# A change to a kernel

A Trainium2 kernel in Tile for eight cores. Each change is traced through the code before it is run; then its result is given, and at the end why.

## The inputs

From the reference program:

~~~python
D_MODEL = 1024
BATCH = 1
SEQ = 2048
DEPTH = 2
HEAD_DIM = 64
ATTN_WIDTH = D_MODEL
N_Q_HEADS = ATTN_WIDTH // HEAD_DIM
N_KV_HEADS = N_Q_HEADS // 4
Q_PER_KV = N_Q_HEADS // N_KV_HEADS
KV_WIDTH = N_KV_HEADS * HEAD_DIM
WINDOW = 128
ATTN_BLOCK = 128
D_INNER = D_MODEL
SSM_HEAD_DIM = 64
N_SSM_HEADS = D_INNER // SSM_HEAD_DIM
N_SSM_GROUPS = 2
SSM_HEADS_PER_GROUP = N_SSM_HEADS // N_SSM_GROUPS
D_STATE = 128
CONV_WIDTH = 4
CHUNK = 128
CONV_CH = D_INNER + 2 * N_SSM_GROUPS * D_STATE
MIX_WIDTH = ATTN_WIDTH + D_INNER
IN_SPLITS = tuple(int(s) for s in np.cumsum([ATTN_WIDTH, KV_WIDTH, KV_WIDTH, ATTN_WIDTH, D_INNER, CONV_CH]))
IN_WIDTH = IN_SPLITS[-1] + N_SSM_HEADS
DEEPNORM_ALPHA = (2.0 * DEPTH) ** 0.25
DEEPNORM_BETA = (8.0 * DEPTH) ** -0.25
LN_EPS = 1e-5
RMS_EPS = 1e-5
kernel_name = "hybrid_swa_sink_ssd_deepnorm"
_drawn_inputs = setup_float32
def setup_float32(seed: int = 0) -> dict:
    key = jax.random.key(0)
    ks = jax.random.split(key, 12)
    f32 = jnp.float32
    x = jax.random.normal(ks[0], (BATCH, SEQ, D_MODEL), f32)
    w_in = jax.random.normal(ks[1], (DEPTH, D_MODEL, IN_WIDTH), f32) * D_MODEL ** -0.5
    conv_w = jax.random.normal(ks[2], (DEPTH, CONV_WIDTH, CONV_CH), f32) * CONV_WIDTH ** -0.5
    conv_b = jax.random.normal(ks[3], (DEPTH, CONV_CH), f32) * 0.02
    dt0 = jnp.exp(jax.random.uniform(ks[4], (DEPTH, N_SSM_HEADS), f32) * (jnp.log(0.1) - jnp.log(0.001)) + jnp.log(0.001))
    dt_bias = dt0 + jnp.log(-jnp.expm1(-dt0))
    a_log = jnp.log(jax.random.uniform(ks[5], (DEPTH, N_SSM_HEADS), f32, 1.0, 16.0))
    d_skip = 1.0 + 0.1 * jax.random.normal(ks[6], (DEPTH, N_SSM_HEADS), f32)
    ssm_norm_w = 1.0 + 0.02 * jax.random.normal(ks[7], (DEPTH, D_INNER), f32)
    sinks = jax.random.normal(ks[8], (DEPTH, N_Q_HEADS), f32)
    w_out = jax.random.normal(ks[9], (DEPTH, MIX_WIDTH, D_MODEL), f32) * (MIX_WIDTH ** -0.5 * DEEPNORM_BETA)
    ln_g = 1.0 + 0.02 * jax.random.normal(ks[10], (DEPTH, D_MODEL), f32)
    ln_b = 0.02 * jax.random.normal(ks[11], (DEPTH, D_MODEL), f32)
    return {"x": x, "w_in": w_in, "conv_w": conv_w, "conv_b": conv_b, "dt_bias": dt_bias,
            "a_log": a_log, "d_skip": d_skip, "ssm_norm_w": ssm_norm_w, "sinks": sinks,
            "w_out": w_out, "ln_g": ln_g, "ln_b": ln_b}
def setup_float32(seed=0):
    import zlib
    import numpy as np
    out = dict(_drawn_inputs(seed))
    spreads = {}
    factors = {'conv_b': 5.864, 'ssm_norm_w': 8.0, 'sinks': 67.087}
    for name, (base, spread) in spreads.items():
        noise = np.random.default_rng([zlib.crc32(name.encode()), seed]).standard_normal(out[name].shape)
        drawn = base * np.exp(spread * noise) if base else spread * noise
        out[name] = __import__('jax').numpy.asarray(drawn.astype(out[name].dtype))
    for name, factor in factors.items():
        out[name] = (out[name] * factor).astype(out[name].dtype)
    return out
def setup_inputs():
    return {k: jnp.asarray(v).astype(jnp.bfloat16) for k, v in setup_float32(0).items()}
~~~

## The kernel

This version passes the check below.

~~~python
import numpy as np
import ml_dtypes
import concourse.bass as bass
import concourse.tile as tile
from concourse import mybir
from concourse.libnrt import PhysicalAddress, get_dma_mask_from_physical, logical_to_physical_core_id
F32 = mybir.dt.float32
BF16 = mybir.dt.bfloat16
U8 = mybir.dt.uint8
ALU = mybir.AluOpType
ACTF = mybir.ActivationFunctionType
AX = mybir.AxisListType
GROUPS = [list(range(8))]
ALPHA = (2.0 * 2) ** 0.25
NBUF = 8
MANUAL = {mybir.EngineType.PE, mybir.EngineType.DVE}
def input_shard_spec():
    return {}
def _constants():
    p = np.arange(128)
    bf = ml_dtypes.bfloat16
    r, c = p[:, None], p[None, :]
    le = (r <= c).astype(np.float32)
    gt = (r > c).astype(np.float32)
    cbf = np.zeros((128, 512), bf)
    cbf[:, 0:128] = np.eye(128).astype(bf)
    cbf[:, 128:256] = le.astype(bf)
    cbf[:, 256:384] = gt.astype(bf)
    mask = np.broadcast_to((c <= r)[:, None, :], (128, 2, 128)).astype(np.uint8).reshape(128, 256)
    cbf[:, 384:512] = np.ascontiguousarray(mask).view(bf)
    cf = np.concatenate([((r - c) % 128).astype(np.float32), le, gt, np.ones((128, 128), np.float32)], 1)
    core = np.zeros((8, 128, 8), np.float32)
    for k in range(8):
        core[k, :, 0] = 0.0 if k == 0 else 1.0
        core[k, :, 4] = 1.0e30 if k == 0 else 0.0
        for t in range(3):
            if k > 0:
                core[k, 3 * (k - 1) + t, 1 + t] = 1.0
    return {"cbf": cbf, "cf": cf, "core": core}
def kernel(tc, ins, outs):
    nc = tc.nc
    V, S, G, T, SY = nc.vector, nc.scalar, nc.gpsimd, nc.tensor, nc.sync
    cons = {k: nc.inline_tensor(v, name="c_" + k) for k, v in _constants().items()}
    x, w_in, w_out = ins["x"], ins["w_in"], ins["w_out"]
    out = outs[0]
    from contextlib import ExitStack
    with ExitStack() as st:
        cp = st.enter_context(tc.sbuf_pool(name="const", bufs=1))
        wp = st.enter_context(tc.sbuf_pool(name="wts", bufs=NBUF))
        lp = st.enter_context(tc.sbuf_pool(name="layer", bufs=1))
        sp = st.enter_context(tc.sbuf_pool(name="work", bufs=2))
        pmm = st.enter_context(tc.psum_pool(name="pmm", bufs=4))
        psS = st.enter_context(tc.psum_pool(name="psS", bufs=1))
        ptp = st.enter_context(tc.psum_pool(name="ptp", bufs=2))
        pid_s = SY.partition_id()
        pid_g = G.partition_id()
        def mm_tile():
            return pmm.tile([128, 512], F32, name="mm", tag="mm")
        def tp_tile():
            return ptp.tile([128, 1024], BF16, name="tp", tag="tp")
        xtok = [lp.tile([128, 1024], BF16, name=f"xtok{b}", tag=f"xtok{b}") for b in range(2)]
        for b in range(2):
            SY.dma_start(out=xtok[b][:], in_=x[0, bass.ds(pid_s * 256 + 128 * b, 128), :])
        cbf = cp.tile([128, 512], BF16, name="cbf")
        S.dma_start(out=cbf[:], in_=cons["cbf"][:, :])
        cf = cp.tile([128, 512], F32, name="cf")
        S.dma_start(out=cf[:], in_=cons["cf"][:, :])
        dist = cf[:, 0:128]
        ident, le_b, gt_b = cbf[:, 0:128], cbf[:, 128:256], cbf[:, 256:384]
        mask_u8 = cbf[:, 384:512].bitcast(U8).rearrange("p (a t) -> p a t", a=2)
        WCH = []
        orders = ((1024, 0, 512, 4608, 3584, 4096, 2560, 3072, 1536, 2048),
                  (1024, 2560, 3072, 0, 512, 4608, 3584, 4096, 1536, 2048))
        for l in range(2):
            WCH += [(l, c) for c in orders[l]] + [(l, -1 - r) for r in range(4)]
        wtile = {}
        wnext = [0]
        def load_next(parts=1, after=None):
            i = wnext[0]
            if i >= len(WCH):
                return
            wnext[0] += 1
            l, c0 = WCH[i]
            if c0 >= 0:
                t = wp.tile([128, 8, 512], BF16, name="w", tag="w")
                src = w_in[l, :, c0:c0 + 512].rearrange("(k p) c -> p k c", p=128)
                if after is not None:
                    G.tensor_copy(t[0:1, 0, 0:1], after)
                n = 8 // parts
                for q in range(parts):
                    SY.dma_start(out=t[:, q * n:(q + 1) * n, :], in_=src[:, q * n:(q + 1) * n, :])
            else:
                r0 = (-1 - c0) * 512
                t = wp.tile([128, 4, 1024], BF16, name="w", tag="w")
                SY.dma_start(out=t[:], in_=w_out[l, r0:r0 + 512, :].rearrange("(c p) m -> p c m", p=128))
            wtile[(l, c0)] = t
        load_next(4)
        halo24 = lp.tile([3, 1024], BF16, name="halo3", tag="halo0")
        SY.dma_start(out=halo24[:], in_=x[0, bass.ds((pid_s * 256 + 2045) % 2048, 3), :])
        core = cp.tile([128, 8], F32, name="core")
        SY.dma_start(out=core[:], in_=cons["core"][bass.ds(pid_s, 1), :, :].rearrange("o p t -> (o p) t"))
        load_next(2)
        vrA = cp.tile([120, 128], BF16, name="vrA")
        G.dma_start(out=vrA[0:96, :], in_=ins["conv_w"].rearrange("l k (c p) -> (l k c) p", p=128))
        wdt2 = cp.tile([128, 2, 8, 16], BF16, name="wdt2")
        G.dma_start(out=wdt2[:, 0], in_=w_in[0, :, 5120:5136].rearrange("(k p) c -> p k c", p=128))
        b4 = cp.tile([128, 4, 32], BF16, name="b4")
        for i, nm in enumerate(("dt_bias", "a_log", "d_skip", "sinks")):
            G.dma_start(out=b4[:, i, :], in_=ins[nm].rearrange("l h -> (l h)").partition_broadcast(128))
        def load_brow(l):
            t = lp.tile([1, 1536], BF16, name="brow", tag="brow")
            G.dma_start(out=t[:], in_=ins["conv_b"][l].rearrange("(o c) -> o c", o=1))
            V.tensor_scalar(t[:], t[:], 0.5, None, ALU.mult)
            return t
        brow = load_brow(0)
        for _ in range(2):
            load_next()
        vrB = cp.tile([16, 128], BF16, name="vrB")
        G.dma_start(out=vrB[0:8, :], in_=ins["ln_g"][0].rearrange("(c p) -> c p", p=128))
        G.dma_start(out=vrB[8:16, :], in_=ins["ln_b"][0].rearrange("(c p) -> c p", p=128))
        def build_diag(l):
            d = lp.tile([128, 48, 128], BF16, name="diag", tag="diag")
            for t0, t1 in ((8, 12), (0, 8)):
                for k in range(4):
                    G.affine_select(out=d[:, k * 12 + t0:k * 12 + t1, :],
                                    in_=cwb[:, l * 48 + k * 12 + t0:l * 48 + k * 12 + t1].unsqueeze(2)
                                    .to_broadcast([128, t1 - t0, 128]),
                                    compare_op=ALU.is_equal, fill=0.0, base=0, pattern=[[0, t1 - t0], [-1, 128]],
                                    channel_multiplier=1)
            return d
        def open_exchange(l):
            kvall = lp.tile([128, 8, 512], BF16, name="kvall", tag="kvall")
            stin = lp.tile([128, 8, 132], BF16, name="stin", tag="stin")
            prev = lp.tile([128, 8, 128], BF16, name="prev", tag="prev")
            outs_ = [kvall, stin, prev]
            if l == 0:
                outs_.append(lp.tile([24, 1024], BF16, name="halo_n", tag="halo1"))
            cm = tc.collective(replica_groups=GROUPS, shared_outs=[t[:] for t in outs_], sems=len(outs_))
            return cm, cm.__enter__(), outs_
        def exchange(cc, i, dst, src, **how):
            inc = cc.remote_dma_broadcast_einops(dst[:], src, remote_sem=cc.sems[i], **how)
            cc.wait_inc(cc.sems[i], inc, acquire=[dst[:]])
        def send_to_root(cc, i, dst, src):
            for arm in tc.SwitchCoreId([mybir.EngineType.Pool], n=256):
                rank = arm.logical % 8
                phys = [logical_to_physical_core_id(arm.logical - rank + q, arm.node_id_4) for q in range(8)]
                root = PhysicalAddress.from_phys(phys[0])
                cc.remote_dma(dst[:, rank, :], src, remote_sem=cc.sems[i], pid=root.pnc, routing_id=root.rid,
                              dma_engine_mask=get_dma_mask_from_physical(arm.pa.phys, phys[0]))
                if rank == 0:
                    total = sum(get_dma_mask_from_physical(p, phys[0]).bit_count() for p in phys)
                    cc.wait_inc(cc.sems[i], total, acquire=[dst[:]])
        def v_project(l, xT, vsb, b):
            wkv = wtile[(l, 1024)]
            ps = mm_tile()
            for k in range(8):
                T.matmul(ps[:, 0:256], lhsT=xT[:, k, 4 + 128 * b:132 + 128 * b],
                         rhs=wkv[:, k, 256:512], start=k == 0, stop=k == 7)
            S.copy(vsb[:, b, :], ps[:, 0:256])
        def k_project(l, xT, kT, kTs):
            wkv = wtile[(l, 1024)]
            for kp in range(2):
                ps = mm_tile()
                for k in range(8):
                    T.matmul(ps[:, :256], lhsT=wkv[:, k, kp * 128:(kp + 1) * 128], rhs=xT[:, k, 4:260],
                             start=k == 0, stop=k == 7)
                V.tensor_copy(kT[:, kp, :], ps[:, :256])
                S.copy(kTs[64:128, kp, :], ps[0:64, :256])
                S.copy(kTs[0:64, kp, :], ps[64:128, :256])
        def zs_project(l, xT, gzs, b, n):
            wz = wtile[(l, 2560 + 512 * n)]
            ps = mm_tile()
            for k in range(8):
                T.matmul(ps[:], lhsT=xT[:, k, 4 + 128 * b:132 + 128 * b], rhs=wz[:, k, :],
                         start=k == 0, stop=k == 7)
            th = sp.tile([128, 512], BF16, name="th5", tag="b1", bufs=4)
            S.activation(th[:], ps[:], ACTF.Tanh, scale=0.5)
            V.scalar_tensor_tensor(gzs[:, b, n * 512:(n + 1) * 512], th[:], 1.0, ps[:], ALU.add, ALU.mult)
        region = st.enter_context(tc.manual_schedule(engines=MANUAL))
        ones = cp.tile([1, 256], BF16, name="ones")
        V.memset(ones[:], 1.0)
        warm = cp.tile([1, 8], F32, name="warm")
        S.activation(warm[:], ones[:, 0:8], ACTF.Exp)
        xT = lp.tile([128, 8, 260], BF16, name="xT", tag="xT")
        for b in range(2):
            tp = tp_tile()
            for k in range(8):
                T.transpose(tp[:, k * 128:(k + 1) * 128], xtok[b][:, k * 128:(k + 1) * 128], ident)
            tv = tp[:].rearrange("p (k t) -> p k t", k=8)
            if b == 0:
                V.tensor_copy(xT[:, :, 4:132], tv)
            else:
                S.copy(xT[:, :, 132:260], tv)
        cm, cc, ex_outs = open_exchange(0)
        for l in range(2):
            last = l == 1
            def bcd(nm, tag):
                t = lp.tile([128, 1024], BF16, name=tag, tag=tag)
                G.dma_start(out=t[:], in_=ins[nm][l].partition_broadcast(128))
                return t
            def bch(ap):
                return ap.unsqueeze(2).to_broadcast([128, 16, 64])
            def bc8(ap):
                return ap.unsqueeze(2).to_broadcast([128, 8, 64])
            def bc2(ap):
                return ap.unsqueeze(1).to_broadcast([128, 2, 16])
            kT = lp.tile([128, 2, 256], BF16, name="kT", tag="kT")
            kTs = lp.tile([128, 2, 256], BF16, name="kTs", tag="kTs")
            vsb = lp.tile([128, 2, 256], BF16, name="vsb", tag="vsb")
            gzs = lp.tile([128, 2, 1024], BF16, name="gzs", tag="gzs")
            if l == 0:
                v_project(l, xT, vsb, 0)
            else:
                v_project(l, xT, vsb, 0)
                zs_project(l, xT, gzs, 0, 0)
                zs_project(l, xT, gzs, 0, 1)
                ln_T_prev(1)
            k_project(l, xT, kT, kTs)
            v_project(l, xT, vsb, 1)
            load_next()
            if l == 0:
                tp = tp_tile()
                T.transpose(tp[:, :96], vrA[0:96, :], ident[:96, :96])
                cwb = cp.tile([128, 96], BF16, name="cwb")
                V.tensor_scalar(cwb[:], tp[:, :96], 0.5, None, ALU.mult)
                diag = build_diag(0)
                bigrow = cp.tile([1, 256], BF16, name="bigrow")
                V.tensor_scalar(bigrow[:], ones[:], core[0:1, 4:5], None, ALU.mult)
                sel = cp.tile([24, 3], BF16, name="sel")
                V.tensor_copy(sel[:], core[0:24, 1:4])
                flag = core[:, 0:1]
                sel3 = cp.tile([3, 3], BF16, name="sel3")
                V.tensor_scalar(sel3[:], ident[0:3, 0:3], core[0:3, 0:1], None, ALU.mult)
                bf = cp.tile([128, 4, 2, 16], F32, name="bf")
                V.tensor_copy(bf[:].rearrange("p a l h -> p (a l h)"), b4[:].rearrange("p a h -> p (a h)"))
                ae = cp.tile([128, 2, 16], F32, name="ae")
                S.activation(ae[:], bf[:, 1], ACTF.Exp)
                V.tensor_scalar(ae[:], ae[:], -1.0, None, ALU.mult)
                nsink = cp.tile([128, 2, 16], F32, name="nsink")
                V.tensor_scalar(nsink[:], bf[:, 3], -1.0, None, ALU.mult)
                dcol = cp.tile([128, 2, 8], F32, name="dcol")
                for a in range(2):
                    V.tensor_copy(dcol[64 * a:64 * a + 64], bf[64 * a:64 * a + 64, 2].rearrange(
                        "p l (k a) -> p l k a", a=2)[:, :, :, a])
                neghalf = cp.tile([128, 2], F32, name="neghalf")
                V.memset(neghalf[:], -0.5)
                alibi = lp.tile([128, 16, 128], F32, name="alibi", tag="alibi")
                for h in range(16):
                    V.tensor_scalar(alibi[:, h, :], dist, float(2.0 ** (-8.0 * (h + 1) / 16)), None, ALU.mult)
                G.dma_start(out=wdt2[:, 1], in_=w_in[1, :, 5120:5136].rearrange("(k p) c -> p k c", p=128))
                tp = tp_tile()
                T.transpose(tp[:, :16], vrB[:], ident[:16, :16])
                lnc = cp.tile([128, 16], F32, name="lnc")
                V.tensor_copy(lnc[:], tp[:, :16])
            if l == 1:
                cm, cc, ex_outs = open_exchange(l)
            kvall, stin, prev = ex_outs[:3]
            hm = lp.tile([128, 512], BF16, name="hm", tag="hm")
            G.tensor_copy(hm[:, 256:512], vsb[:, 1, :])
            G.tensor_copy(hm[:, 0:256].rearrange("p (a t) -> p a t", a=2), kT[:, :, 128:256])
            exchange(cc, 0, kvall, hm[:], repeat="R p f -> S p R f")
            if l == 0:
                for _ in range(NBUF - 4):
                    load_next(1, hm[0:1, 0:1])
            if l == 1:
                diag = build_diag(1)
                brow = load_brow(1)
            wnb, lng, lnb = bcd("ssm_norm_w", "wnb"), bcd("ln_g", "lng"), bcd("ln_b", "lnb")
            diagD = lp.tile([128, 8, 128], BF16, name="diagD", tag="diagD")
            G.affine_select(out=diagD[:], in_=dcol[:, l, :].unsqueeze(2).to_broadcast([128, 8, 128]),
                            compare_op=ALU.is_equal, fill=0.0, base=0, pattern=[[0, 8], [-1, 128]],
                            channel_multiplier=1)
            wdt = wdt2[:, l]
            pd = mm_tile()
            for b in range(2):
                for k in range(8):
                    T.matmul(pd[:, b * 16:b * 16 + 16], lhsT=xT[:, k, 4 + 128 * b:132 + 128 * b], rhs=wdt[:, k, :],
                             start=k == 0, stop=k == 7)
            u = sp.tile([128, 2, 16], F32, name="u", bufs=1)
            V.tensor_tensor(u[:], pd[:, 0:32].rearrange("p (b h) -> p b h", b=2), bc2(bf[:, 0, l, :]), ALU.add)
            e1 = sp.tile([128, 2, 16], F32, name="e1", bufs=1)
            V.scalar_tensor_tensor(e1[:], u[:], -1.0, u[:], ALU.mult, ALU.min)
            S.activation(e1[:], e1[:], ACTF.Exp)
            S.activation(e1[:], e1[:], ACTF.Ln, bias=1.0)
            dt = lp.tile([128, 2, 16], F32, name="dt", tag="dt")
            V.scalar_tensor_tensor(dt[:], u[:], 0.0, e1[:], ALU.max, ALU.add)
            dA = lp.tile([128, 2, 16], F32, name="dA", tag="dA")
            V.tensor_tensor(dA[:], dt[:], bc2(ae[:, l, :]), ALU.mult)
            dAb = lp.tile([128, 2, 16], BF16, name="dAb", tag="dAb")
            V.tensor_copy(dAb[:], dA[:])
            ex = lp.tile([128, 3, 2, 16], F32, name="ex", tag="ex")
            ecs, dte, cdec = ex[:, 0], ex[:, 1], ex[:, 2]
            dd0 = lp.tile([128, 16], F32, name="dd0", tag="dd0")
            def cumsums():
                pc = mm_tile()
                for i in range(3):
                    T.matmul(pc[:, i * 32:(i + 1) * 32], lhsT=cf[:, 128 + i * 128:256 + i * 128],
                             rhs=dA[:].rearrange("p b h -> p (b h)"), start=True, stop=True)
                S.activation(ex[:].rearrange("p a b h -> p (a b h)"), pc[:, 0:96], ACTF.Exp)
                V.tensor_tensor(dd0[:], dte[:, 0, :], cdec[:, 1, :], ALU.mult)
            def halo_cols():
                ph = mm_tile()
                for k in range(8):
                    T.matmul(ph[:, k * 3:(k + 1) * 3], lhsT=halo24[:, k * 128:(k + 1) * 128], rhs=sel[:] if l > 0 else sel3[:],
                             start=True, stop=True)
                if l == 0:
                    V.tensor_copy(xT[:, :, 1:4], ph[:, 0:24].rearrange("p (k t) -> p k t", k=8))
                else:
                    fb = sp.tile([128, 8], F32, name="fb", bufs=1)
                    V.tensor_scalar(fb[:], lnc[:, 8:16], flag, None, ALU.mult)
                    for k in range(8):
                        V.tensor_scalar(xT[:, k, 1:4], ph[:, k * 3:(k + 1) * 3], lnc[:, k:k + 1],
                                        fb[:, k:k + 1], ALU.mult, ALU.add)
            xsT = lp.tile([128, 8, 256], BF16, name="xsT", tag="xsT")
            bcT = lp.tile([128, 4, 256], BF16, name="bcT", tag="bcT")
            xrs = {}
            def xproj(c):
                wx = wtile[(l, 3584 + 512 * (c // 4))]
                ps = mm_tile()
                o = (c % 4) * 128
                for k in range(8):
                    T.matmul(ps[:, :259], lhsT=wx[:, k, o:o + 128], rhs=xT[:, k, 1:260],
                             start=k == 0, stop=k == 7)
                xr = sp.tile([128, 260], BF16, name="xr", bufs=3)
                S.copy(xr[:, 0:259], ps[:, :259])
                xrs[c] = xr
                if c % 4 == 3:
                    load_next()
            def xconv(c):
                xr = xrs.pop(c)
                pcv = mm_tile()
                T.matmul(pcv[:, :256], lhsT=brow[:, c * 128:(c + 1) * 128], rhs=ones[:], start=True, stop=False)
                for t in range(4):
                    T.matmul(pcv[:, :256], lhsT=diag[:, t * 12 + c, :], rhs=xr[:, t:t + 256],
                             start=False, stop=t == 3)
                th = sp.tile([128, 256], BF16, name="th", bufs=3)
                S.activation(th[:], pcv[:, :256], ACTF.Tanh)
                dst = xsT[:, c, :] if c < 8 else bcT[:, c - 8, :]
                V.scalar_tensor_tensor(dst, th[:], 1.0, pcv[:, :256], ALU.add, ALU.mult)
            qTs = [lp.tile([128, 4, 256], BF16, name=f"qT{kp}", tag=f"qT{kp}") for kp in range(2)]
            def q_tile(kp, g):
                wq = wtile[(l, 512 * kp)]
                ps = mm_tile()
                for k in range(8):
                    T.matmul(ps[:, :256], lhsT=wq[:, k, g * 128:(g + 1) * 128],
                             rhs=xT[:, k, 4:260], start=k == 0, stop=k == 7)
                S.activation(qTs[kp][:, g, :], ps[:, :256], ACTF.Copy, scale=-0.125)
                if g == 3:
                    load_next()
            kvh = lp.tile([128, 768], BF16, name="kvh", tag="kvh")
            def halo_kv():
                G.tensor_copy(kvh[:, 256:768],
                              kvall[:].rearrange("p r f -> p (r f)")[:, bass.ds(((pid_g + 7) % 8) * 512, 512)])
                S.copy(kvh[64:128, 0:256], kvh[0:64, 256:512])
                S.copy(kvh[0:64, 0:256], kvh[64:128, 256:512])
            acc = {}
            def att_a(kp, b, gp):
                kv = 2 * kp + gp
                qT = qTs[kp]
                if gp == 0:
                    acc[kp, b] = (sp.tile([128, 8], F32, name="mx"), sp.tile([128, 8], F32, name="sm"))
                mx, sm = acc[kp, b]
                pe = sp.tile([128, 4, 128], F32, name="pe", tag="f2", bufs=2)
                P = sp.tile([128, 4, 128], BF16, name="P")
                Ss = [psS.tile([128, 2, 256], F32, name=f"S{s}", tag=f"S{s}") for s in range(2)]
                if b == 0:
                    for s in range(2):
                        T.matmul(Ss[s][:, :, 0:128], lhsT=ones[:, 0:128],
                                 rhs=bigrow[:].rearrange("o (a t) -> o a t", a=2), start=True, stop=False)
                for gi in range(2):
                    for s in range(2):
                        pr = slice(64 * s, 64 * s + 64)
                        ks = kT if s == gp else kTs
                        lq = qT[pr, 2 * gp + gi, b * 128:(b + 1) * 128]
                        if b == 1:
                            T.matmul(Ss[s][:, gi, :], lhsT=lq, rhs=ks[pr, kp, 0:256], start=True, stop=True)
                        else:
                            kh = 256 if s == gp else 0
                            T.matmul(Ss[s][:, gi, 0:128], lhsT=lq, rhs=kvh[pr, kh + kp * 128:kh + (kp + 1) * 128],
                                     start=False, stop=False)
                    if b == 0:
                        for s in range(2):
                            pr = slice(64 * s, 64 * s + 64)
                            ks = kT if s == gp else kTs
                            lq = qT[pr, 2 * gp + gi, b * 128:(b + 1) * 128]
                            T.matmul(Ss[s][:, gi, 128:256], lhsT=lq, rhs=ks[pr, kp, 0:128],
                                     start=False, stop=gi == 1)
                for s in range(2):
                    V.copy_predicated(Ss[s][:, :, 0:128], mask_u8, Ss[s][:, :, 128:256])
                    for gi in range(2):
                        h = 4 * kv + 2 * gi + s
                        i, j = 2 * s + gi, 4 * gp + 2 * gi + s
                        V.tensor_tensor_reduce(pe[:, i, :], Ss[s][:, gi, 0:128], alibi[:, h, :],
                                               op0=ALU.add, op1=ALU.min, scale=1.0,
                                               scalar=nsink[:, l, h:h + 1], accum_out=mx[:, j:j + 1])
                        S.activation(P[:, i, :], pe[:, i, :], ACTF.Exp, bias=mx[:, j:j + 1], scale=-1.0,
                                     accum_out=sm[:, j:j + 1])
                acc[kp, b, gp] = P
            def att_b(kp, b, gp):
                P = acc.pop((kp, b, gp))
                tp = tp_tile()
                for i in range(4):
                    T.transpose(tp[:, i * 128:(i + 1) * 128], P[:, i, :], ident)
                tv = tp[:, 0:512].rearrange("p (i t) -> p i t", i=4)
                po = sp.tile([128, 4, 128], BF16, name="po")
                pp = sp.tile([128, 4, 128], BF16, name="pp")
                V.tensor_tensor(po[:], tv, le_b.unsqueeze(1).to_broadcast([128, 4, 128]), ALU.mult)
                V.tensor_tensor(pp[:], tv, gt_b.unsqueeze(1).to_broadcast([128, 4, 128]), ALU.mult)
                acc[kp, b, gp, 1] = (po, pp)
            an = {}
            def att_c(kp, b, gp):
                kv = 2 * kp + gp
                po, pp = acc.pop((kp, b, gp, 1))
                if gp == 0:
                    acc[kp, b, "av"] = mm_tile()
                av = acc[kp, b, "av"]
                vprev = (vsb[:, 0, kv * 64:(kv + 1) * 64] if b == 1
                         else kvh[:, 512 + kv * 64:512 + (kv + 1) * 64])
                for s in range(2):
                    for gi in range(2):
                        i, j = 2 * s + gi, 4 * gp + 2 * gi + s
                        o = av[:, j * 64:(j + 1) * 64]
                        T.matmul(o, lhsT=po[:, i, :], rhs=vsb[:, b, kv * 64:(kv + 1) * 64],
                                 start=True, stop=False)
                        T.matmul(o, lhsT=pp[:, i, :], rhs=vprev, start=False, stop=True)
                if gp == 1:
                    mx, sm = acc[kp, b]
                    es = sp.tile([128, 8], F32, name="es")
                    V.tensor_tensor(es[:], bf[:, 3, l, 8 * kp:8 * kp + 8], mx[:], ALU.add)
                    S.activation(es[:], es[:], ACTF.Exp)
                    den = sp.tile([128, 8], F32, name="den")
                    V.tensor_tensor(den[:], sm[:], es[:], ALU.add)
                    V.reciprocal(den[:], den[:])
                    a_ = sp.tile([128, 8, 64], BF16, name="an", bufs=4)
                    V.scalar_tensor_tensor(a_[:], av[:].rearrange("p (h d) -> p h d", h=8), 0.5,
                                           den[:].unsqueeze(2).to_broadcast([128, 8, 64]), ALU.mult, ALU.mult)
                    an[kp, b] = a_
            gzt = {}
            def za_tile(kp, g):
                wz = wtile[(l, 1536 + 512 * kp)]
                if g == 0:
                    gzt[kp] = lp.tile([128, 4, 256], BF16, name=f"gz{kp}", tag=f"gz{kp}")
                ps = mm_tile()
                for k in range(8):
                    T.matmul(ps[:, :256], lhsT=wz[:, k, g * 128:(g + 1) * 128],
                             rhs=xT[:, k, 4:260], start=k == 0, stop=k == 7)
                th = sp.tile([128, 256], BF16, name="th", bufs=3)
                S.activation(th[:], ps[:, :256], ACTF.Tanh, scale=0.5)
                V.scalar_tensor_tensor(gzt[kp][:, g, :], th[:], 1.0, ps[:, :256], ALU.add, ALU.mult)
                if g == 3:
                    load_next()
            def gate(kp, b):
                tp = tp_tile()
                for g in range(4):
                    T.transpose(tp[:, g * 128:(g + 1) * 128],
                                an[kp, b][:, 2 * g:2 * g + 2, :].rearrange("p h d -> p (h d)"), ident)
                V.tensor_tensor(attT[kp][:, :, b * 128:(b + 1) * 128], tp[:, 0:512].rearrange("p (g t) -> p g t", g=4),
                                gzt[kp][:, :, b * 128:(b + 1) * 128], ALU.mult)
            xdt, btok = {}, {}
            def b_tok(c):
                tb = tp_tile()
                for g in range(2):
                    T.transpose(tb[:, g * 128:(g + 1) * 128], bcT[:, g, c * 128:(c + 1) * 128], ident)
                bt = sp.tile([128, 256], BF16, name="btok")
                S.copy(bt[:], tb[:, 0:256])
                btok[c] = bt
            def x_tok(c, g):
                tp = tp_tile()
                for k in range(4):
                    T.transpose(tp[:, k * 128:(k + 1) * 128], xsT[:, 4 * g + k, c * 128:(c + 1) * 128], ident)
                if g == 0:
                    xdt[c] = lp.tile([128, 16, 64], BF16, name=f"xdt{c}", tag=f"xdt{c}")
                hs = slice(8 * g, 8 * g + 8)
                V.tensor_tensor(xdt[c][:, hs, :], tp[:, 0:512].rearrange("p (h d) -> p h d", h=8),
                                bc8(dt[:, c, hs]), ALU.mult)
            xds = {}
            def x_decay(eng, c, g, f):
                e = sp.tile([128, 8, 64], BF16, name="xdd", tag="xdd", bufs=4)
                hs = slice(8 * g, 8 * g + 8)
                eng.tensor_tensor(e[:], xdt[c][:, hs, :], bc8(f[:, hs]), ALU.mult)
                xds[c, g] = e
            msg = lp.tile([128, 8, 132], BF16, name="msg", tag="msg")
            def states(g):
                ps = mm_tile()
                for c in (0, 1):
                    T.matmul(ps[:], lhsT=btok[c][:, g * 128:(g + 1) * 128],
                             rhs=xds[c, g][:].rearrange("p h d -> p (h d)"), start=c == 0, stop=c == 1)
                S.copy(msg[:, g * 4:(g + 1) * 4, 0:128], ps[:].rearrange("p (o f) -> p o f", o=4))
            def send_states():
                dec = sp.tile([128, 8, 2], F32, name="dec", bufs=1)
                V.tensor_tensor(dec[:], cdec[:, 0, :].rearrange("p (o h) -> p o h", o=8),
                                cdec[:, 1, :].rearrange("p (o h) -> p o h", o=8), ALU.mult)
                V.tensor_copy(msg[:, :, 128:130], dec[:])
                V.tensor_tensor(msg[:, :, 130:132], dec[:], msg[:, :, 128:130], ALU.subtract)
                exchange(cc, 1, stin, msg[:], rearrange="R p S f -> S p R f")
            def scan():
                carry = sp.tile([128, 8, 2, 64], F32, name="carry", tag="f4")
                V.memset(carry[:, 0, :, :], 0.0)
                rdec = sp.tile([128, 8, 2], F32, name="rdec", bufs=1)
                V.tensor_tensor(rdec[:], stin[:, :, 128:130], stin[:, :, 130:132], ALU.add)
                for r in range(7):
                    for h in range(2):
                        V.scalar_tensor_tensor(carry[:, r + 1, h, :], carry[:, r, h, :], rdec[:, r, h:h + 1],
                                               stin[:, r, h * 64:(h + 1) * 64], ALU.mult, ALU.add)
                pmsg = lp.tile([128, 8, 128], BF16, name="pmsg", tag="pmsg")
                V.tensor_copy(pmsg[:], carry[:].rearrange("p r h d -> p r (h d)"))
                exchange(cc, 2, prev, pmsg[:], rearrange="R p S f -> S p R f")
            cbms, lxs = {}, {}
            def decay_cb(c):
                pcb = mm_tile()
                for g in range(2):
                    T.matmul(pcb[:, g * 128:(g + 1) * 128], lhsT=bcT[:, g, c * 128:(c + 1) * 128],
                             rhs=bcT[:, 2 + g, c * 128:(c + 1) * 128], start=True, stop=True)
                cbms[c] = sp.tile([128, 2, 128], BF16, name="cbm")
                V.tensor_tensor(cbms[c][:], pcb[:, 0:256].rearrange("p (g t) -> p g t", g=2),
                                le_b.unsqueeze(1).to_broadcast([128, 2, 128]), ALU.mult)
            def decay_q(c, q4):
                hs = slice(q4 * 4, q4 * 4 + 4)
                R = sp.tile([128, 4, 128], BF16, name="R", tag="R", bufs=2)
                G.affine_select(out=R[:], in_=dAb[:, c, hs].unsqueeze(2).to_broadcast([128, 4, 128]),
                                compare_op=ALU.is_ge, fill=0.0, base=0, pattern=[[0, 4], [1, 128]],
                                channel_multiplier=-1)
                ps = mm_tile()
                T.matmul(ps[:], lhsT=gt_b, rhs=R[:].rearrange("p h t -> p (h t)"), start=True, stop=True)
                lx = sp.tile([128, 4, 128], BF16, name="lx", tag="b1", bufs=4)
                S.activation(lx[:].rearrange("p h t -> p (h t)"), ps[:], ACTF.Exp)
                V.tensor_tensor(mid[:, 16 * c + q4 * 4:16 * c + q4 * 4 + 4, :], lx[:],
                                cbms[c][:, q4 // 2, :].unsqueeze(1).to_broadcast([128, 4, 128]), ALU.mult)
            def own_state():
                for g in range(2):
                    x_decay(G, 0, g, dte[:, 0, :])
                for g in range(2):
                    hs = slice(g * 8, g * 8 + 8)
                    ps = mm_tile()
                    T.matmul(ps[:], lhsT=btok[0][:, g * 128:(g + 1) * 128],
                             rhs=xds[0, g][:].rearrange("p h d -> p (h d)"), start=True, stop=True)
                    S.copy(s0[:, hs, :].rearrange("p h d -> p (h d)"), ps[:])
            pv0 = prev[:].rearrange("p o (h d) -> p (o h) d", h=2)
            def prev_state():
                tmp1 = sp.tile([128, 16, 64], F32, name="tmp1", tag="f4")
                G.tensor_tensor(tmp1[:], pv0, bch(cdec[:, 0, :]), ALU.mult)
                G.tensor_tensor(prev1, tmp1[:], s0, ALU.add)
            t1s, gts, sss = {}, {}, {}
            def y_off(c, g):
                hs = slice(g * 8, g * 8 + 8)
                pvc = pv0 if c == 0 else prev1
                po_ = mm_tile()
                T.matmul(po_[:], lhsT=bcT[:, 2 + g, c * 128:(c + 1) * 128],
                         rhs=pvc[:, hs, :].rearrange("p h d -> p (h d)"), start=True, stop=True)
                t1 = sp.tile([128, 8, 64], BF16, name="t1", tag="b1", bufs=4)
                V.tensor_tensor(t1[:], po_[:].rearrange("p (h d) -> p h d", h=8), bc8(ecs[:, c, hs]), ALU.mult)
                t1s[c, g] = t1
            def y_all(c, g):
                if g == 0:
                    gts[c] = sp.tile([128, 2, 512], BF16, name="gt", tag="b2", bufs=2)
                    sss[c] = sp.tile([128, 2], F32, name="ss")
                gt, ss = gts[c], sss[c]
                py = mm_tile()
                for k in range(4):
                    T.matmul(py[:, k * 128:(k + 1) * 128], lhsT=xsT[:, 4 * g + k, c * 128:(c + 1) * 128],
                             rhs=diagD[:, 4 * g + k, :], start=k == 0, stop=False)
                for h in range(8):
                    T.matmul(py[:, h * 64:(h + 1) * 64], lhsT=mid[:, 16 * c + g * 8 + h, :],
                             rhs=xdt[c][:, g * 8 + h, :], start=False, stop=False)
                T.matmul(py[:], lhsT=ident, rhs=t1s[c, g][:].rearrange("p h d -> p (h d)"), start=False, stop=True)
                V.tensor_tensor(gt[:, g, :], py[:], gzs[:, c, g * 512:(g + 1) * 512], ALU.mult)
                sq = sp.tile([128, 512], BF16, name="sq", tag="b1", bufs=4)
                S.activation(sq[:], gt[:, g, :], ACTF.Square, accum_out=ss[:, g:g + 1])
            gns = {}
            def y_norm(c):
                gt, ss = gts[c], sss[c]
                V.tensor_scalar(ss[:], ss[:], 1.0 / 512, 4.0e-5, ALU.mult, ALU.add)
                rs = sp.tile([128, 2], F32, name="rs")
                G.tensor_tensor(rs[:], ss[:], neghalf[:], ALU.pow)
                gn = sp.tile([128, 1024], BF16, name="gn", tag="b2", bufs=2)
                for g in range(2):
                    V.scalar_tensor_tensor(gn[:, g * 512:(g + 1) * 512], gt[:, g, :], rs[:, g:g + 1],
                                           wnb[:, g * 512:(g + 1) * 512], ALU.mult, ALU.mult)
                gns[c] = gn
            def y_T(c):
                tp = tp_tile()
                for k in range(8):
                    T.transpose(tp[:, k * 128:(k + 1) * 128], gns[c][:, k * 128:(k + 1) * 128], ident)
                S.copy(ssmT[:, :, c * 128:(c + 1) * 128], tp[:].rearrange("p (k t) -> p k t", k=8))
            ops, rr = {}, {}
            def out_part(b, n, i0, i1):
                if i0 == 0:
                    ops[b, n] = (psS.tile([128, 512], F32, name=f"S{n}", tag=f"S{n}") if b == 0 else mm_tile())
                ps = ops[b, n]
                for i in range(i0, i1):
                    if i < 8:
                        lh = attT[i // 4][:, i % 4, b * 128:(b + 1) * 128]
                    else:
                        lh = ssmT[:, i - 8, b * 128:(b + 1) * 128]
                    T.matmul(ps[:], lhsT=lh, rhs=wtile[(l, -1 - i // 4)][:, i % 4, n * 512:(n + 1) * 512],
                             start=i == 0, stop=i == 15)
                if i1 == 16:
                    if n == 0:
                        rr[b] = (sp.tile([128, 1024], F32, name="r", tag="f4"), sp.tile([128, 2, 6], F32, name="bst"))
                    r, bst = rr[b]
                    V.scalar_tensor_tensor(r[:, n * 512:(n + 1) * 512], xtok[b][:, n * 512:(n + 1) * 512],
                                           float(ALPHA), ps[:], ALU.mult, ALU.add)
                    V.bn_stats(bst[:, n, :], r[:, n * 512:(n + 1) * 512])
            def ln_stats(b):
                r, bst = rr[b]
                mv = sp.tile([128, 2], F32, name="mv")
                V.bn_aggr(mv[:], bst[:].rearrange("p a b -> p (a b)"))
                rstd = sp.tile([128, 1], F32, name="rstd")
                V.tensor_scalar(rstd[:], mv[:, 1:2], 1.0e-5, None, ALU.add)
                G.tensor_tensor(rstd[:], rstd[:], neghalf[:, 0:1], ALU.pow)
                return r, mv, rstd
            nrms = {}
            def ln_mid(b):
                r, mv, rstd = ln_stats(b)
                nrm = sp.tile([128, 1024], BF16, name="nrm", tag="nrm")
                V.tensor_scalar(nrm[:], r[:], mv[:, 0:1], rstd[:], ALU.subtract, ALU.mult)
                nrms[b] = nrm
                if b == 1:
                    exchange(cc, 3, ex_outs[3], nrm[125:128, :], repeat="R p f -> S (R p) f")
            def ln_T(b):
                nrm = nrms[b]
                tp = tp_tile()
                for k in range(8):
                    T.transpose(tp[:, k * 128:(k + 1) * 128], nrm[:, k * 128:(k + 1) * 128], ident)
                for k in range(8):
                    dst = xT_n[:, k, 4 + 128 * b:132 + 128 * b]
                    src = tp[:, k * 128:(k + 1) * 128]
                    if k % 2:
                        S.activation(dst, src, ACTF.Identity, bias=lnc[:, 8 + k:9 + k], scale=lnc[:, k:k + 1])
                    else:
                        V.tensor_scalar(dst, src, lnc[:, k:k + 1], lnc[:, 8 + k:9 + k], ALU.mult, ALU.add)
            def ln_last(b):
                r, mv, rstd = ln_stats(b)
                obf = lp.tile([128, 1024], BF16, name=f"ob{b}", tag=f"xdt{b}")
                for n in range(2):
                    cs = slice(n * 512, (n + 1) * 512)
                    ob = obf[:, cs]
                    V.tensor_scalar(ob, r[:, cs], mv[:, 0:1], rstd[:], ALU.subtract, ALU.mult)
                    V.tensor_tensor(ob, ob, lng[:, cs], ALU.mult)
                    V.tensor_tensor(ob, ob, lnb[:, cs], ALU.add)
                    send_to_root(fcc, 2 * b + n, fins[2 * b + n], ob)
                    ov = out[0].rearrange("(r b p) d -> b p r d", r=8, b=2)[b]
                    SY.dma_start(out=ov[:, :, cs], in_=fins[2 * b + n][:])
            for g in range(4):
                q_tile(0, g)
            att_a(0, 1, 0)
            halo_cols()
            q_tile(1, 0)
            q_tile(1, 1)
            att_b(0, 1, 0)
            att_a(0, 1, 1)
            q_tile(1, 2)
            q_tile(1, 3)
            cumsums()
            halo_kv()
            groups = [(0, 1, 0), (0, 1, 1), (1, 1, 0), (1, 1, 1), (0, 0, 0), (0, 0, 1), (1, 0, 0), (1, 0, 1)]
            tiles = [8, 9, 10, 11, 0, 1, 2, 3, 4, 5, 6, 7]
            seq = []
            for i, c in enumerate(tiles):
                seq.append((xproj, c))
                if i > 0:
                    seq.append((xconv, tiles[i - 1]))
            seq.append((xconv, tiles[-1]))
            att_c(*groups[0])
            att_b(*groups[1])
            pos = 0
            for i in range(2, 9):
                if i < 8:
                    att_a(*groups[i])
                take = 4 if i in (2, 5) else 3
                part = seq[pos:pos + take]
                pos += take
                part[0][0](part[0][1])
                part[1][0](part[1][1])
                att_c(*groups[i - 1])
                for f, c in part[2:]:
                    f(c)
                if i == 4:
                    b_tok(0)
                if i == 5:
                    b_tok(1)
                if i == 6:
                    x_tok(0, 0)
                    x_decay(G, 0, 0, dd0[:])
                if i == 7:
                    x_tok(1, 0)
                    x_decay(G, 1, 0, dte[:, 1, :])
                if i < 8:
                    att_b(*groups[i])
            for f, c in seq[pos:]:
                f(c)
            states(0)
            zs_project(l, xT, gzs, 1, 0)
            x_tok(0, 1)
            x_decay(G, 0, 1, dd0[:])
            x_tok(1, 1)
            x_decay(V, 1, 1, dte[:, 1, :])
            zs_project(l, xT, gzs, 1, 1)
            states(1)
            send_states()
            if l == 0:
                zs_project(l, xT, gzs, 0, 0)
            load_next()
            mid = lp.tile([128, 48, 128], BF16, name="mid", tag="diag")
            s0 = mid[:, 32:40, :].rearrange("p a t -> p (a t)").rearrange("p (h d) -> p h d", h=16)
            prev1 = mid[:, 40:48, :].rearrange("p a t -> p (a t)").rearrange("p (h d) -> p h d", h=16)
            decay_cb(0)
            decay_cb(1)
            if l == 0:
                zs_project(l, xT, gzs, 0, 1)
            load_next()
            za_tile(0, 0)
            decay_q(0, 0)
            za_tile(0, 1)
            decay_q(0, 1)
            za_tile(0, 2)
            decay_q(0, 2)
            scan()
            if last:
                cm.__exit__(None, None, None)
                fins = [wp.tile([128, 8, 512], BF16, name="fin", tag="w") for _ in range(3)]
                fins.append(lp.tile([128, 8, 512], BF16, name="fin3", tag="alibi"))
                for t in fins:
                    G.memset(t[:], 0.0)
            za_tile(0, 3)
            decay_q(0, 3)
            late = lp.tile([128, 16, 256], BF16, name="late", tag="kvall")
            attT = [late[:, 0:4], late[:, 4:8]]
            ssmT = late[:, 8:16]
            za_tile(1, 0)
            own_state()
            gate(0, 0)
            za_tile(1, 1)
            decay_q(1, 0)
            za_tile(1, 2)
            decay_q(1, 1)
            za_tile(1, 3)
            gate(1, 0)
            decay_q(1, 2)
            y_off(0, 0)
            y_off(0, 1)
            prev_state()
            gate(0, 1)
            decay_q(1, 3)
            y_all(0, 0)
            y_all(0, 1)
            if last:
                cm = tc.collective(replica_groups=GROUPS, shared_outs=[t[:] for t in fins], sems=4)
                fcc = cm.__enter__()
            gate(1, 1)
            out_part(0, 0, 0, 8)
            y_norm(0)
            y_off(1, 0)
            y_off(1, 1)
            out_part(0, 1, 0, 8)
            y_T(0)
            y_all(1, 0)
            y_all(1, 1)
            out_part(0, 0, 8, 16)
            out_part(0, 1, 8, 16)
            y_norm(1)
            if last:
                ln_last(0)
            else:
                xT_n = lp.tile([128, 8, 260], BF16, name="xT_n", tag="xT")
                ln_mid(0)
            out_part(1, 0, 0, 8)
            y_T(1)
            out_part(1, 1, 0, 8)
            out_part(1, 0, 8, 16)
            out_part(1, 1, 8, 16)
            if last:
                ln_last(1)
            else:
                ln_T(0)
                ln_mid(1)
            cm.__exit__(None, None, None)
            for _ in range(4):
                load_next()
            if not last:
                xtok_n = [None, None]
                for b in range(2):
                    xtok_n[b] = lp.tile([128, 1024], BF16, name=f"xtok{b}", tag=f"xtok{b}")
                    G.tensor_tensor(xtok_n[b][:], nrms[b][:], lng[:], ALU.mult)
                    G.tensor_tensor(xtok_n[b][:], xtok_n[b][:], lnb[:], ALU.add)
                ln_T_prev = ln_T
                xT, xtok, halo24 = xT_n, xtok_n, ex_outs[3]
~~~

## The check

Each version is built for the chip and then run in the instruction-level simulator with its race detector on. The run must end, and the outputs must be finite and agree with the reference within bounds. A version can fail by a data race, a semaphore race, a deadlock, NaN or inf, wrong values, a read of memory that it has not written, or a refusal by the build. The simulator fills memory that was never written with NaN and refuses most reads of bytes that still belong to an earlier tile. Tile gives a tile its slot at its first write; tiles of one tag take their slots in the order in which the code first writes them, while other ready work may be reordered; a deadlock over slots is found when the kernel is built. The race detector takes semaphore waits and drains, with what follows from them, as order. Queue order serves between TensorE's matmuls and transposes, except in the row-tile case below; on another engine it does not order a compute instruction's write after an earlier compute instruction's read, whatever the distance. It also counts as data races, when nothing orders them, two engines on one PSUM bank and 32-partition quadrant, reads included; two matmuls from different row tiles of one tiling mode into one bank and quadrant; and two Pool instructions in which different Q7 cores both read or both write the same 16 partitions, the cores being counted from each operand's start partition. A wait on an engine's compute instruction covers its earlier compute instructions. Most reads of SBUF or PSUM bytes last written under another tensor's name are refused, padding included.

## Change 1, to the kernel above

~~~diff
--- before.py
+++ after.py
@@ -157,16 +157,16 @@
                 T.matmul(ps[:, 0:256], lhsT=xT[:, k, 4 + 128 * b:132 + 128 * b],
                          rhs=wkv[:, k, 256:512], start=k == 0, stop=k == 7)
             S.copy(vsb[:, b, :], ps[:, 0:256])
-        def k_project(l, xT, kT, kTs):
+        def k_project(l, xT, kT, kTs, t0=0, t1=256):
             wkv = wtile[(l, 1024)]
             for kp in range(2):
                 ps = mm_tile()
                 for k in range(8):
-                    T.matmul(ps[:, :256], lhsT=wkv[:, k, kp * 128:(kp + 1) * 128], rhs=xT[:, k, 4:260],
+                    T.matmul(ps[:, :t1 - t0], lhsT=wkv[:, k, kp * 128:(kp + 1) * 128], rhs=xT[:, k, 4 + t0:4 + t1],
                              start=k == 0, stop=k == 7)
-                V.tensor_copy(kT[:, kp, :], ps[:, :256])
-                S.copy(kTs[64:128, kp, :], ps[0:64, :256])
-                S.copy(kTs[0:64, kp, :], ps[64:128, :256])
+                V.tensor_copy(kT[:, kp, t0:t1], ps[:, :t1 - t0])
+                S.copy(kTs[64:128, kp, t0:t1], ps[0:64, :t1 - t0])
+                S.copy(kTs[0:64, kp, t0:t1], ps[64:128, :t1 - t0])
         def zs_project(l, xT, gzs, b, n):
             wz = wtile[(l, 2560 + 512 * n)]
             ps = mm_tile()
@@ -213,9 +213,13 @@
             else:
                 v_project(l, xT, vsb, 0)
                 zs_project(l, xT, gzs, 0, 0)
+                k_project(l, xT, kT, kTs, 0, 128)
+                ln_T_prev(1)
                 zs_project(l, xT, gzs, 0, 1)
-                ln_T_prev(1)
-            k_project(l, xT, kT, kTs)
+            if l == 0:
+                k_project(l, xT, kT, kTs)
+            else:
+                k_project(l, xT, kT, kTs, 128, 256)
             v_project(l, xT, vsb, 1)
             load_next()
             if l == 0:
@@ -242,8 +246,6 @@
                 for a in range(2):
                     V.tensor_copy(dcol[64 * a:64 * a + 64], bf[64 * a:64 * a + 64, 2].rearrange(
                         "p l (k a) -> p l k a", a=2)[:, :, :, a])
-                neghalf = cp.tile([128, 2], F32, name="neghalf")
-                V.memset(neghalf[:], -0.5)
                 alibi = lp.tile([128, 16, 128], F32, name="alibi", tag="alibi")
                 for h in range(16):
                     V.tensor_scalar(alibi[:, h, :], dist, float(2.0 ** (-8.0 * (h + 1) / 16)), None, ALU.mult)
@@ -565,13 +567,12 @@
                 T.matmul(py[:], lhsT=ident, rhs=t1s[c, g][:].rearrange("p h d -> p (h d)"), start=False, stop=True)
                 V.tensor_tensor(gt[:, g, :], py[:], gzs[:, c, g * 512:(g + 1) * 512], ALU.mult)
                 sq = sp.tile([128, 512], BF16, name="sq", tag="b1", bufs=4)
-                S.activation(sq[:], gt[:, g, :], ACTF.Square, accum_out=ss[:, g:g + 1])
+                S.activation(sq[:], gt[:, g, :], ACTF.Square, scale=512.0 ** -0.5, accum_out=ss[:, g:g + 1])
             gns = {}
             def y_norm(c):
                 gt, ss = gts[c], sss[c]
-                V.tensor_scalar(ss[:], ss[:], 1.0 / 512, 4.0e-5, ALU.mult, ALU.add)
                 rs = sp.tile([128, 2], F32, name="rs")
-                G.tensor_tensor(rs[:], ss[:], neghalf[:], ALU.pow)
+                G.tensor_scalar(rs[:], ss[:], 4.0e-5, -0.5, ALU.add, ALU.pow)
                 gn = sp.tile([128, 1024], BF16, name="gn", tag="b2", bufs=2)
                 for g in range(2):
                     V.scalar_tensor_tensor(gn[:, g * 512:(g + 1) * 512], gt[:, g, :], rs[:, g:g + 1],
@@ -606,8 +607,7 @@
                 mv = sp.tile([128, 2], F32, name="mv")
                 V.bn_aggr(mv[:], bst[:].rearrange("p a b -> p (a b)"))
                 rstd = sp.tile([128, 1], F32, name="rstd")
-                V.tensor_scalar(rstd[:], mv[:, 1:2], 1.0e-5, None, ALU.add)
-                G.tensor_tensor(rstd[:], rstd[:], neghalf[:, 0:1], ALU.pow)
+                G.tensor_scalar(rstd[:], mv[:, 1:2], 1.0e-5, -0.5, ALU.add, ALU.pow)
                 return r, mv, rstd
             nrms = {}
             def ln_mid(b):
@@ -625,7 +625,7 @@
                 for k in range(8):
                     dst = xT_n[:, k, 4 + 128 * b:132 + 128 * b]
                     src = tp[:, k * 128:(k + 1) * 128]
-                    if k % 2:
+                    if k % 2 and b == 0:
                         S.activation(dst, src, ACTF.Identity, bias=lnc[:, 8 + k:9 + k], scale=lnc[:, k:k + 1])
                     else:
                         V.tensor_scalar(dst, src, lnc[:, k:k + 1], lnc[:, 8 + k:9 + k], ALU.mult, ALU.add)
@@ -753,26 +753,27 @@
             y_off(1, 0)
             y_off(1, 1)
             out_part(0, 1, 0, 8)
+            out_part(1, 0, 0, 8)
             y_T(0)
             y_all(1, 0)
             y_all(1, 1)
             out_part(0, 0, 8, 16)
+            y_norm(1)
             out_part(0, 1, 8, 16)
-            y_norm(1)
             if last:
                 ln_last(0)
             else:
                 xT_n = lp.tile([128, 8, 260], BF16, name="xT_n", tag="xT")
                 ln_mid(0)
-            out_part(1, 0, 0, 8)
+            out_part(1, 1, 0, 8)
             y_T(1)
-            out_part(1, 1, 0, 8)
             out_part(1, 0, 8, 16)
+            if not last:
+                ln_T(0)
             out_part(1, 1, 8, 16)
             if last:
                 ln_last(1)
             else:
-                ln_T(0)
                 ln_mid(1)
             cm.__exit__(None, None, None)
             for _ in range(4):
~~~

### Trace

**Step 1. Hunks in order.**
- `k_project` gains `t0, t1`. It touches mm PSUM tiles, `xT[:, k, 4+t0:4+t1]`, and columns t0:t1 of `kT` and `kTs`.
- Layer 1 start: keys 0:128 are projected before `ln_T_prev(1)`, which moves ahead of the second `zs_project`. Keys 128:256 follow.
- `neghalf` and its memset are removed.
- The `Square` activation gets `scale=512.0 ** -0.5`. In `y_norm` a Vector op goes and a Pool `tensor_scalar` add/pow replaces the pow.
- `ln_stats`: the same replacement, reading `mv[:, 1:2]` and writing `rstd`.
- `ln_T`: for b = 1 all eight blocks go to Vector.
- Tail: `out_part(1, 0, 0, 8)` moves before `y_T(0)`, `y_norm(1)` before `out_part(0, 1, 8, 16)`, `out_part(1, 1, 0, 8)` before `y_T(1)`, and `ln_T(0)` before `out_part(1, 1, 8, 16)`.

**Step 2. Split key projection: coverage.** For layer 0 the defaults give `ps[:, :256]`, `xT` 4:260 and `kT` 0:256, as before. In layer 1 the first call reads `xT` 4:132 and writes `kT` 0:128; the second reads 132:260 and writes 128:256. The union is the full 256 columns for both `kp` and for both halves of `kTs`. Is 4:132 written by then? `ln_T(0)` in layer 0 writes `xT_n[:, k, 4:132]`, and `xT = xT_n` is set at the end of that pass. Is 132:260 written before the second call? `ln_T_prev(1)` stands in front of it. The halo copy `kT[:, :, 128:256]` into `hm` comes after both calls. Every read has its writer.

**Step 3. Closures.** `ln_T_prev` reads `nrms` and `xT_n` by name at call time. The rebinding `nrms = {}` of layer 1 stands later than the call, and `xT_n` is rebound only under `not last`. The call still sees layer 0's tiles.

**Step 4. PSUM slots at layer 1's start.** Four mm slots. Call the order v0→a, zs00→b, k0→c, k1→d, zs01→a, k0'→b, k1'→c, v1→d. Slot a for zs01 needs `S.copy(vsb...)` of v0. Slot b for k0' needs the Vector gating of zs00, which stands earlier in the Vector order. Slots c and d need the `kT` and `kTs` copies, also earlier. Could Vector block on something behind PE? `ln_T_prev(1)`'s Vector ops wait for transposes that PE issues just after the first k matmuls, and those transposes wait on `nrms[1]`, written by Vector in layer 0. No cycle.

**Step 5. mm slots in the tail.** First writes run: y_all(0,0) a, y_all(0,1) b, y_off(1,0) c, y_off(1,1) d, out(1,0) a, y_all(1,0) b, y_all(1,1) c, out(1,1) d. The long-lived tile is out(1,0), open from early until its 8..16 half. Does it starve anyone? y_all(1,0) takes b, freed by `V.tensor_tensor(gt[:, g, :], py[:]...)` of y_all(0,1). y_all(1,1) takes c, freed when `t1s[1,0]` is written. out(1,1) takes d, freed by `t1s[1,1]`. The next taker of a is a tile of layer 1, after `V.scalar_tensor_tensor(r...)` has read out(1,0). Four slots suffice.

**Step 6. Accumulation left open.** out(1,0) opens with `start=i == 0` and is completed at i = 15. Between come starts in other tiles. The Trainium skill on PSUM says a starting matmul clears has-written bits over its whole 2 KiB bank and quadrants, so a shared bank would ruin the sum. Each mm tile is 512 fp32 = 2048 bytes, one bank; the pools take 4 + 2 + 2 = 8 banks. No other tile lies in that bank.

**Step 7. Operands of the early out_part(1,0,0,8).** It reads `attT[0..1][:, :, 128:256]`, written by `gate(0, 1)` and `gate(1, 1)`, both ahead in the code. Its weights are `wtile[(l, -1)]` and `wtile[(l, -2)]`, the same tiles that `out_part(0, 0, 0, 8)` has already used; later uses keep them live. out_part(1,1,0,8) reads no `ssmT`, so preceding `y_T(1)` costs nothing in data.

**Step 8. y_norm(1) moved up.** Vector's `gn` waits on Pool's `rs`, which waits on `Square` of y_all(1,1); those matmuls precede it on PE. Tag b2 has two slots in the order gt0, gn0, gt1, gn1. gn1 needs gn0 released, by `y_T(0)`'s transposes, which PE runs before y_all(1,0). Does Vector stalling here block PE from out_part(0,1,8,16)? That needs `ssmT` from `S.copy` only, and `S1` is already its own. No loop.

**Step 9. ln_T(0) moved up.** It needs `nrms[0]` from `ln_mid(0)`, earlier. The tp tiles run y_T(0), y_T(1), ln_T(0): two slots, the third needs y_T(0)'s `S.copy`, whose data are complete. `xT_n` shares tag xT with one slot; the old `xT` was last read by the za_tile and projection matmuls, all earlier. Tag f4 keeps its order r0 then r1, since r1 is still first touched in out_part(1,0,8,16).

**Step 10. Normalisation algebra.** The Trainium skill on ScalarE gives out = func(scale·in + bias), so each square is g²/512 and the accumulator holds the mean. Pool then computes (mean + 4e-5)^-0.5, equal to the old value. In `ln_stats`, (var + 1e-5)^-0.5 likewise. Both are positive, so no NaN from pow.

**Step 11. New Pool operands.** `ss`, `rs`, `mv`, `rstd` are SBUF fp32 tiles starting at partition 0 in all operands, so Pool stays out of PSUM and each core keeps its own partitions. Pow already runs on Pool in the passing code, and two-immediate `tensor_scalar` with add last or first is used on Vector; whether Pool takes this form, the Trainium skill does not say, and no printed rule refuses it. `rstd` is now first written by Pool, in code order; Vector's readers wait through Tile. `ss` is written by ScalarE for g = 0 and 1 before Pool reads it.

**Step 12. Removed neghalf.** Its uses were the two pow calls only; both are gone. No name dangles.

**Step 13. ln_T with b = 1.** All eight blocks use the `V.tensor_scalar` form already used for even k, with `lnc` fp32 scalars and one PSUM input. All columns 132:260 are written.

**Step 14. Weighing.** No step leaves a fault. The riskiest new access is the accumulation out(1,0) held open across y_all(1,*); it is closed by the whole-bank `[128, 512]` F32 mm tile and four slots. Next is the Pool `tensor_scalar` with pow, a small chance of a refusal. The forecast is that the version should pass.

Verdict before the run: it passes the check (chance of passing: 88 in 100).

### Result

The version was refused by the build.

~~~text
AssertionError: tensor_scalar on nc.gpsimd: op0=add and op1=pow must each be one of bypass, add, subtract, mult, max, min, is_equal, is_gt, is_ge, is_le, is_lt, the Pool engine's TENSOR_SCALAR op set (neuron-cc: NCC_IXCG966 "Instruction engine check failed (Pool)"; a bit-vector op pair is a Vector-engine-only form there, NCC_IBIR766). not_equal and the bit-vector ops run on nc.vector.tensor_scalar; divide, pow, mod and abs_max on neither engine's tensor_scalar
~~~

## Trying a fix

The message refuses a `tensor_scalar` on `nc.gpsimd` with `op0=add` and `op1=pow`: its Pool set holds `add` but not `pow`, and it allows `pow` on neither engine's `tensor_scalar`. Change 1 wrote that pair twice, `G.tensor_scalar(rs[:], ss[:], 4.0e-5, -0.5, ALU.add, ALU.pow)` in `y_norm` and the `1.0e-5` form in `ln_stats`. Whichever was built first, both need mending. The passing kernel took the power with `G.tensor_tensor` against `neghalf`, which change 1 removed. A repair can supply that form and its -0.5 operand again, with the epsilon added first. Adding it by a Pool `tensor_scalar` with `add` alone keeps the Vector instruction out, as change 1 set out to do; a Vector add would undo that part. The `Square` scale already supplies the mean and stays.

~~~diff
--- before.py
+++ after.py
@@ -247,4 +247,6 @@
                     V.tensor_copy(dcol[64 * a:64 * a + 64], bf[64 * a:64 * a + 64, 2].rearrange(
                         "p l (k a) -> p l k a", a=2)[:, :, :, a])
+                neghalf = cp.tile([128, 2], F32, name="neghalf")
+                V.memset(neghalf[:], -0.5)
                 alibi = lp.tile([128, 16, 128], F32, name="alibi", tag="alibi")
                 for h in range(16):
@@ -573,5 +575,6 @@
                 gt, ss = gts[c], sss[c]
                 rs = sp.tile([128, 2], F32, name="rs")
-                G.tensor_scalar(rs[:], ss[:], 4.0e-5, -0.5, ALU.add, ALU.pow)
+                G.tensor_scalar(rs[:], ss[:], 4.0e-5, None, ALU.add)
+                G.tensor_tensor(rs[:], rs[:], neghalf[:], ALU.pow)
                 gn = sp.tile([128, 1024], BF16, name="gn", tag="b2", bufs=2)
                 for g in range(2):
@@ -608,5 +611,6 @@
                 V.bn_aggr(mv[:], bst[:].rearrange("p a b -> p (a b)"))
                 rstd = sp.tile([128, 1], F32, name="rstd")
-                G.tensor_scalar(rstd[:], mv[:, 1:2], 1.0e-5, -0.5, ALU.add, ALU.pow)
+                G.tensor_scalar(rstd[:], mv[:, 1:2], 1.0e-5, None, ALU.add)
+                G.tensor_tensor(rstd[:], rstd[:], neghalf[:, 0:1], ALU.pow)
                 return r, mv, rstd
             nrms = {}
~~~

Pool's `tensor_scalar` now carries only `add`, which the message permits, and `pow` returns to the `tensor_tensor` form of the passing kernel. Both Pool instructions start at partition 0, so each core reads what it wrote, and Tile orders the pair. `neghalf` again takes its small constant tile. The remaining risk is a second fault hidden by the early refusal, in the reordered tail or the split key projection; the slot orders there close on reading. Chance of passing: 88 in 100.

The patched version passed the check.

The run confirms that the build takes `add` alone in a Pool `tensor_scalar`, with `pow` in `tensor_tensor`, and that the rest of change 1 passes with it. It tests no hunk alone, and the patched version was not run on a chip. The patch cures the fault for the check. It gives up the removal of `neghalf` and the single Pool instruction per power. A Vector add before each `G.tensor_tensor` is another place to mend.

## Why change 1 failed

The deciding rule comes from the message: both ops of a Pool `tensor_scalar` must belong to a fixed set, and a power is outside it.

The kernel before the change kept the two apart: Vector's `tensor_scalar` did mult and add, or add alone, and Pool raised to the power through `G.tensor_tensor(rs[:], ss[:], neghalf[:], ALU.pow)`, a different instruction.

On a chip. The build refuses this version, so no program exists and nothing reaches a chip.

The trace in hindsight. Step 11 went wrong. It closed on "no printed rule refuses it" and took "Pow already runs on Pool in the passing code" as support, though that pow is a `tensor_tensor` with a `neghalf` operand, and no `tensor_scalar` in the passing kernel, on any engine, uses pow. Its remark that the two-immediate form "with add last or first is used on Vector" is half false: the passing kernel has one such line, with `ALU.mult, ALU.add`, and none of its two-op `tensor_scalar` lines puts add first. The passing kernel spent a constant tile, shared by both powers, and a second instruction on each power, which was a hint but not the rule itself; the message gives the op set.

Step 12 found no dangling name, which is true, but did not ask why `neghalf` existed. Step 14 ranked the refusal second, as a small chance, behind the open accumulation of `out_part(1, 0, 0, 8)`. The patched version leaves that accumulation as it was, and it passed the check.

To carry over. When a change folds an op into another instruction form, check that op against that form on that engine: `pow` accepted by Pool's `tensor_tensor` says nothing about `tensor_scalar`, where the builder refuses it.
